# A change to a kernel

A Trainium2 kernel in raw Bass. Each change is traced through the code before it is run; then its result is given, and at the end why.

## The inputs

From the reference program:

~~~python
D_MODEL = 1024
BATCH = 1
SEQ = 256
DEPTH = 2
D_FF = 2816
NORM_EPS = 1e-6
N_BRANCH = 4
GDN_HEADS = 4
GDN_DK = 64
GDN_DV = 64
GDN_CONV = 4
GDN_CHUNK = 64
S5_GROUPS = 16
S5_GROUP_WIDTH = 16
S5_STATE = 64
S5_WIDTH = S5_GROUPS * S5_GROUP_WIDTH
LRU_WIDTH = 256
LRU_BLOCKS = 4
LRU_BLOCK_WIDTH = LRU_WIDTH // LRU_BLOCKS
LRU_CONV = 4
LRU_C = 8.0
RET_HEADS = 4
RET_DK = 64
RET_DV = 64
RET_CHUNK = 128
ROPE_BASE = 10000.0
BRANCH_WIDTH = 256
IN_SPLITS = (
    GDN_HEADS * (2 * GDN_DK + GDN_DV),
    GDN_HEADS * GDN_DV,
    GDN_HEADS,
    GDN_HEADS,
    S5_WIDTH,
    LRU_WIDTH,
    LRU_WIDTH,
    RET_HEADS * RET_DK,
    RET_HEADS * RET_DK,
    RET_HEADS * RET_DV,
    RET_HEADS * RET_DV,
    N_BRANCH * D_MODEL,
)
N_IN = sum(IN_SPLITS)
kernel_name = "hybrid_gdn_s5_rglru_retnet_macaron"
F32 = jnp.float32
~~~

The reference program's inputs, by name, type and shape:

~~~text
x: float32 [1, 256, 1024]
positions: int32 [1, 256]
ffn1_norm: float32 [2, 1024]
ffn1_w_gate: float32 [2, 1024, 2816]
ffn1_w_up: float32 [2, 1024, 2816]
ffn1_w_down: float32 [2, 2816, 1024]
mix_norm: float32 [2, 1024]
w_in: float32 [2, 1024, 6920]
gdn_conv_w: float32 [2, 4, 768]
gdn_a_log: float32 [2, 4]
gdn_dt_bias: float32 [2, 4]
gdn_norm_w: float32 [2, 64]
s5_lambda_re: float32 [2, 16, 64]
s5_lambda_im: float32 [2, 16, 64]
s5_b_re: float32 [2, 16, 64, 16]
s5_b_im: float32 [2, 16, 64, 16]
s5_c_re: float32 [2, 16, 16, 64]
s5_c_im: float32 [2, 16, 16, 64]
s5_d: float32 [2, 16, 16]
s5_log_dt: float32 [2, 16]
s5_w_glu: float32 [2, 256, 256]
s5_b_glu: float32 [2, 256]
lru_conv_w: float32 [2, 4, 256]
lru_conv_b: float32 [2, 256]
lru_w_a: float32 [2, 4, 64, 64]
lru_b_a: float32 [2, 256]
lru_w_i: float32 [2, 4, 64, 64]
lru_b_i: float32 [2, 256]
lru_lambda: float32 [2, 256]
ret_norm_w: float32 [2, 256]
w_branch: float32 [2, 4, 256, 1024]
w_out: float32 [2, 1024, 1024]
ffn2_norm: float32 [2, 1024]
ffn2_w_gate: float32 [2, 1024, 2816]
ffn2_w_up: float32 [2, 1024, 2816]
ffn2_w_down: float32 [2, 2816, 1024]
final_norm: float32 [1024]
~~~

## The kernel

This version passes the check below. Parts that the changes do not touch are left out, as marked.

~~~python
import math
import numpy as np
import concourse.bass as bass
from concourse import mybir
from contextlib import ExitStack
F32 = mybir.dt.float32
F32R = mybir.dt.float32r
ALU = mybir.AluOpType
ACT = mybir.ActivationFunctionType
P = 128
SEQ, DM, DFF, DEPTH = 256, 1024, 2816, 2
KD = DM // P
# ... lines 13 to 23 left out
TWO_PI = 2.0 * math.pi
ROUND = 12582912.0
GRID = 384.0
PI_C = [float(np.float32(x)) for x in (6.28125, 0.0019350051879882812, 3.0199159819567e-07)]
PI_SAFE = 3.1415925
SIN_SCALE = 6.283185
PCOLS = {}
_at = 0
for _name, _n in [("n1", 8), ("nm", 8), ("n2", 8), ("gconv", 24), ("dtb", 1), ("alog", 1), ("gnorm", 1),
                  ("lre", 8), ("lim", 8), ("ldt", 8), ("s5d", 2), ("bglu", 2), ("lconv", 8), ("lcb", 2),
                  ("lba", 2), ("lbi", 2), ("lam", 2), ("rnorm", 2), ("sbr", 256), ("sbi", 256),
                  ("scr", 256), ("sci", 256), ("wglu", 512), ("wa", 256), ("wi", 256)]:
    PCOLS[_name] = (_at, _at + _n)
    _at += _n
NPAR = _at
NORMS = PCOLS["gconv"][0]
CCOLS = {}
_at = 0
for _name, _n in [("ident", 128), ("one", 1), ("freq", 1), ("fnorm", 8), ("bo", 128), ("incl", 128),
                  ("lev", 128 * LEVELS), ("perm", 128), ("rmask", 4 * 256)]:
    CCOLS[_name] = (_at, _at + _n)
    _at += _n
NCST = _at
EARLY = CCOLS["bo"][0]
PROJ = ["ba", "qkv0", "qkv1", "qkv2", "lx", "ly", "su", "z", "rq", "rk", "rg", "rv"]
SLAB = 53152
DOWN_K = [(0, 8), (8, 15), (15, 22)]
def _pieces():
    out = []
    def pair(name):
        out.extend([(f"{name}.0", 8, None), (f"{name}.1", 8, name)])
    def first_two(a, b):
        out.extend((f"{name}.{o}", 8, name if o else None) for o in range(2) for name in (a, b))
    def ffn(f):
        first_two(f"gu{f}_0", f"gu{f}_1")
        for m in range(2, MF):
            pair(f"gu{f}_{m}")
        for j in range(4):
            for o in range(2):
                for n, (a, b) in enumerate(DOWN_K):
                    if j == 3:
                        unit = f"dn{f}_3{'ab'[o]}" if n == 2 else None
                    else:
                        unit = f"dn{f}_{j}" if (o, n) == (1, 2) else None
                    out.append((f"dn{f}_{j}.{3 * o + n}", b - a, unit))
    ffn(1)
    for name in PROJ:
        if name == "ba":
            out.append(("ba.0", 8, "ba"))
        else:
            pair(name)
    for i in range(16):
        pair(f"g{i}")
    for m in range(KD):
        out.append((f"mg{m}.0", 8, f"mg{m}b"))
    first_two("wo0", "wo1")
    pair("wo2")
    out.extend([("wo3.0", 8, "wo3a"), ("wo3.1", 8, "wo3b")])
    ffn(2)
    return out
PIECES = _pieces()
NP = len(PIECES)
PIECE_INDEX = {name: i for i, (name, _, _) in enumerate(PIECES)}
UNIT_PIECES = {}
for _i, (_name, _, _) in enumerate(PIECES):
    UNIT_PIECES.setdefault(_name.split(".")[0], []).append(_i)
UNIT_ORDER = list(UNIT_PIECES)
STREAM = PIECES[RAW_SLOTS:] + PIECES[:RAW_SLOTS]
PIECE_AT = {}
_at = 0
for _name, _n, _ in STREAM:
    PIECE_AT[_name] = _at
    _at += P * P * _n
BY_POOL = [i for i, (_n, _, _) in enumerate(PIECES)
           if _n.startswith("mg") or _n in [f"g{_k}.1" for _k in range(11, 16)] + ["wo0.0", "wo1.0"]]
BY_DVE = [i for i in range(len(PIECES)) if i not in BY_POOL]
MAIN = ([(f"gu1_{m}", "dve") for m in range(MF)] + [(f"dn1_{j}", "dve") for j in ("0", "1", "2", "3a", "3b")]
        + [("invm", "dve")] + [(n, "act") for n in PROJ] + [(f"g{i}", "act") for i in range(16)]
        + [(f"mg{m}{ab}", "dve") for m in range(KD) for ab in "ab"] + [(f"wo{i}", "dve") for i in ("0", "1", "2", "3a", "3b")]
        + [(f"gu2_{m}", "dve") for m in range(MF)] + [(f"dn2_{j}", "dve") for j in ("0", "1", "2", "3a", "3b")])
# ... lines 104 to 113 stand in the diff
           ("ws1", "dve"), ("oi1", "act"), ("su1", "dve"), ("sc2", "dve"), ("sc3", "dve"),
           ("ws2", "dve"), ("oi2", "act"), ("su2", "dve"), ("ro", "act"),
           ("ws3", "dve"), ("oi3", "act"), ("glu", "act"), ("rm", "dve"),
           ("oa0", "dve"), ("oa1", "dve"), ("gs", "act"), ("rv2", "act")])
class Now:
    layer = 0
class Units:
    def __init__(self, order, banks):
        self.order, self.banks = [(layer, name, engine) for layer in range(DEPTH) for name, engine in order], banks
        self.index = {(layer, name): i for i, (layer, name, _) in enumerate(self.order)}
        self.names = {name for name, _ in order}
    def at(self, name):
        return self.index[Now.layer, name]
    def bank(self, name):
        return self.banks[self.at(name) % len(self.banks)]
    def ready(self, name):
        return self.at(name) + 1
    def up_to(self, i):
        return sum(1 for _, _, engine in self.order[:i + 1] if engine == self.order[i][2])
    def previous(self, name):
        i = self.at(name) - len(self.banks)
        return (self.order[i][2], self.up_to(i)) if i >= 0 else None
    def taken(self, name):
        return self.up_to(self.at(name))
PER_LAYER = {"xf": KD - 1, "xh": 3 * KD, "scaled": 2 * KD, "gated": 2 * MF, "inverse": 2, "inv_copied": 2, "hh": 2 * MF, "hidden": 2 * MF, "squares": 15, "sums": 3, "rms": 3, "inv_rms": 3, "normed_dve": KD // 2, "normed_pool": KD // 2, "lowc": 2 * LEVELS, "sum_high": KD, "summed": KD, "merged": KD, "s5s": NST, "s5x": NST, "s5y": NST, "pool": NST}
def trunk(nc, weights, params, consts, positions, x_in, y_out):
    ctx = ExitStack()
    with ctx:
        base = -(-nc.sbuf_base // 32) * 32
        ctx.enter_context(nc.sbuf_tensor("slab", [P, SLAB + 8], F32))
        place = {"": 0}
        def sb(name, cols, dt=F32, over=None, skip=0):
            if over is None:
                place[name] = place[""]
                place[""] += -(-cols // 8) * 8
                assert place[""] <= SLAB, place[""]
            else:
                place[name] = place[over] + skip
            return nc.alloc_sbuf_tensor_at(name, [P, cols], dt, offset=base + 4 * place[name])
        def two(name, n=2, t=SEQ, dt=F32, over=None, skip=0):
            return sb(name, n * t, dt, over, skip)[:].rearrange("p (k t) -> p k t", k=n)
        x = sb("x", KD * SEQ)[:].rearrange("p (k t) -> p k t", k=KD)
        raw = sb("raw", RAW_SLOTS * SLOT)
        whi, wlo = sb("whi", SLOTS * SLOT, F32R), sb("wlo", SLOTS * SLOT, F32R)
        cst = sb("cst", NCST)
        par = sb("par", NPAR)
        sb("before_xh", 16)
        xh = two("xh", KD, dt=F32R)
        wide = sb("wide", 32 * SEQ)[:].rearrange("p (k t) -> p k t", k=32)
        hh = two("hh", MF, dt=F32R, over="wide")
        gates = wide
        griffin = wide[:, 30:32, :]
        cosE = wide[:, 22:30, :]
        sinE = sb("sinE", 8 * SEQ)[:].rearrange("p (k t) -> p k t", k=8)
        qkvp = two("qkvp", 6, SEQ + 3)
        qkv = two("qkv", 6)
        zz, su, ly = two("zz"), two("su"), two("ly")
        lxp = two("lxp", 2, SEQ + 3)
        ret = two("ret", 8)
        rq, rk, rg, rv = (ret[:, 2 * i:2 * i + 2, :] for i in range(4))
        flat8 = two("flat8", 8)
        brh = sb("brh", 8 * SEQ, F32R, over="flat8")[:].rearrange("p (n k t) -> p n k t", n=NB, k=2)
        sb("before_xl", 32)
        xl = two("xl", KD, dt=F32R)
        big = sb("big", 24 * SEQ)
        hl = two("hl", MF, dt=F32R, over="big")
        def mats(i):
            return big[:, i * 8 * P:i * 8 * P + 4 * P].rearrange("p (h t j c) -> p h t j c", h=2, t=2, j=2)
        dec, attn, low, mt = (mats(i) for i in (0, 1, 2, 5))
        mxy = big[:, 24 * P:32 * P].rearrange("p (h c) -> p h c", h=2)
        mx, my = (big[:, 24 * P:32 * P].rearrange("p (h n t j c) -> p h n t j c", h=2, n=2, t=2, j=2)[:, :, n] for n in range(2))
        chunks = [slice(0, 64), slice(64, P)]
        lowc = [big[:, c:c + 4 * P].rearrange("p (h t j c) -> p h t j c", h=2, t=2, j=2) for c in (512, 1536, 4096, 4608, 5632, 0)]
        flat = lambda m: m.rearrange("p h t j c -> p h (t j c)")
        kbe, kdec, vb = (qkvp[:, 2 * i:2 * i + 2, 3:] for i in range(3))
        uu = big[:, 22 * SEQ:24 * SEQ].rearrange("p (k t) -> p k t", k=2)
        wT = big[:, 8 * SEQ:10 * SEQ].rearrange("p (k t) -> p k t", k=2)
        state = big[:, 10 * SEQ:11 * SEQ].rearrange("p (t c) -> p t c", t=2)
        egb, qdec = two("egb"), two("qdec")
# ... lines 193 to 209 left out
        main = Units(MAIN, psum[0:3])
        side = Units(SIDE, psum[3:7])
# ... lines 212 to 214 left out
        once = {n: nc.alloc_semaphore(n) for n in (
            "small_loads", "masks", "position_load", "x_load", "x_load2", "tables_load", "pre_dve", "remainders",
            "squares_in", "squares_added", "sums_in", "rms_in", "inv_in", "pre_act", "pre_pool", "fin_dve", "fin_pe", "stored",
            "raw0", "raw1", "raw2", "high", "low_dve", "low_pool", "part", "main", "main_dve", "main_act", "side", "side_dve", "side_act", *PER_LAYER)}
        per_layer = {}
        def S(name):
            if name in once:
                return once[name]
            if (Now.layer, name) not in per_layer:
                per_layer[Now.layer, name] = nc.alloc_semaphore(f"{name}_{Now.layer}")
            return per_layer[Now.layer, name]
# ... lines 226 to 315 left out
        def tensor_layer(pe):
# ... lines 317 to 447 left out
            if not Now.layer:
                pe.wait_ge(once["small_loads"], 16)
                keep_busy(24)
            ffn(1, 0)
            keep_busy(3)
            pe.wait_ge(*since("inv_rms", 1))
            inverse_norms("m")
            first_two(["ba", "qkv0"], norm_tile, 7)
            for unit in PROJ[2:8]:
                pair(unit)
            pe.wait_ge(S("par"), 16)
            pe.wait_ge(once["tables_load"], 16)
            pe.wait_ge(S("lru_conv"), 1)
            xc = tmpA
            for unit, wname in (("lr", "wa"), ("li", "wi")):
                ps = side_bank(unit)
                for t in range(2):
                    last = mm(ps[:, t * SEQ:(t + 1) * SEQ], par_(wname, t * P, (t + 1) * P), xc[:, t, :], start=True, stop=True)
                last.then_inc(S("side"), 1)
            pair("rq")
            pair("rk")
            for unit, q0, ev in (("l2q", 0, 1), ("l2k", 2, 2)):
                pe.wait_ge(S("qk_sq"), ev)
                ps = side_bank(unit)
                for t in range(2):
                    last = mm(ps[:, t * SEQ:(t + 1) * SEQ], bo, mx_sq[:, q0 + t, :], start=True, stop=True)
                last.then_inc(S("side"), 1)
            pair("rg")
            pe.wait_ge(S("rows"), 1)
            ps = side_bank("rowt")
            for j in range(2):
                last = nc.tensor.transpose(ps[:, j * P:(j + 1) * P], rows[:, j * P:(j + 1) * P], ident)
            last.then_inc(S("side"), 1)
            ps, tiles = main_bank("rv"), [piece("rv.0"), piece("rv.1")]
            for j in range(2):
                c = slice(j * P, (j + 1) * P)
                for k in range(KD):
                    wh, wl = (w.rearrange("p (k o) m -> p k (o m)", o=2)[:, k % 4, :] for w in tiles[k // 4])
                    last = product(ps[:, j * SEQ:(j + 1) * SEQ], (xh[:, k, c], xl[:, k, c]), (wh, wl), k == 0, k == KD - 1)
                    if (j, k) == (1, 3):
                        last.then_inc(S("part"), 1)
            last.then_inc(S("main"), 1)
            def gate(i):
                pair(f"g{i}")
            ps = side_bank("eb")
            for t in range(2):
                for hp in range(2):
                    h = 2 * t + hp
                    last = mm(ps[64 * hp:64 * hp + 64, t * SEQ:(t + 1) * SEQ], ident[0:32, h:h + 1].to_broadcast([32, 64]), rows[0:32], start=True, stop=True)
            last.then_inc(S("side"), 1)
            gate(0)
            pe.wait_ge(S("k_normed"), 1)
            for unit, q0 in (("ktr", 2), ("vtr", 4)):
                ps = side_bank(unit)
                for j in range(2):
                    for t in range(2):
                        last = nc.tensor.transpose(ps[:, j * 256 + t * P:j * 256 + (t + 1) * P], qkv[:, q0 + t, j * P:(j + 1) * P], ident)
                last.then_inc(S("side"), 1)
            def over_all(unit, row, hp):
                ps = side_bank(unit)
                for t in range(2):
                    h = 2 * t + hp
                    for n, r in enumerate(chunks):
                        last = mm(halves(ps[r, t * P:(t + 1) * P]), ident[row:row + 32, row + h:row + h + 1].to_broadcast([32, 64]),
                                  rows[row:row + 32].rearrange("p (j n c) -> p j n c", j=2, n=2)[:, :, n, :], start=True, stop=True)
                last.then_inc(S("side"), 1)
            def against_k(unit, q0, hp):
                ps = side_bank(unit)
                r = slice(64 * hp, 64 * hp + 64)
                for t in range(2):
                    for j in range(2):
                        o = (t * 2 + j) * 64
                        for n, out in enumerate(chunks):
                            c = slice(j * P + 64 * n, j * P + 64 * n + 64)
                            last = mm(ps[out, o:o + 64], qkv[r, 2 + t, c], qkv[r, q0 + t, c], start=True, stop=True)
                last.then_inc(S("side"), 1)
            over_all("gb0", 0, 0)
            over_all("gb1", 0, 1)
            gate(1)
            against_k("kk0", 2, 0)
# ... lines 528 to 542 stand in the diff
                o = ybank[q:q + 32, (s // 4) * SEQ:(s // 4 + 1) * SEQ]
# ... lines 544 to 550 stand in the diff
                        pe.wait_ge(S("y_first"), hp + 1)
                    else:
                        pe.wait_ge(*since("lowc", 2 * lv + hp + 1))
                    if lv == 1:
                        pe.wait_ge(S("side_act"), side.taken(f"t{hp}_0"))
                    if lv > 1:
                        pe.wait_ge(S("side_dve"), side.taken(f"xy{hp}_{lv - 1}"))
                    ps = side_bank(f"t{hp}_{lv}")
                    for i in range(4):
                        t, j = i // 2, i % 2
                        for r in chunks:
                            a, b = (my[r, hp, t, j, :], ident[r, r]) if lv == 0 else (lowc[lv][r, hp, t, j, :], mx[r, hp, t, j, :])
                            last = mm(ps[r, i * 64:(i + 1) * 64], a, b, start=True, stop=True)
                    last.then_inc(S("side"), 1)
                    half(f"g{4 + lv}", hp)
                    if lv:
                        pe.wait_ge(S("side_act"), side.taken(f"t{hp}_{lv}"))
                    for n in LEVEL_UNITS[lv]:
                        ps = side_bank(f"{n}{hp}_{lv}")
                        for o, a, b in ((0, my, mt), (256, mt, my)) if n == "xy" else ((256, mt, my),):
                            for i in range(4):
                                t, j = i // 2, i % 2
# ... lines 573 to 584 stand in the diff
                        ps = side_bank(unit)
                        for t in range(2):
                            last = mm(ps[:, t * SEQ:(t + 1) * SEQ], cst_("perm"), src[:, t, :], start=True, stop=True)
                        last.then_inc(S("side"), 1)
            gate(10)
            pe.wait_ge(S("side_dve"), side.taken(f"ty1_{LEVELS - 1}"))
            ps = side_bank("u")
            for h in range(NH):
                t, hp = h // 2, h % 2
                for j in range(2):
                    o = j * 256 + h * DH
                    for r in chunks:
                        last = mm(ps[r, o:o + DH], my[r, hp, t, j, :], vb[r, j, h * DH:(h + 1) * DH], start=True, stop=True)
            last.then_inc(S("side"), 1)
            for n, r in enumerate(chunks):
                ps = side_bank(f"w{n}")
                for i in range(4):
                    t, j = i // 2, i % 2
                    for hp in range(2):
                        h = 2 * t + hp
                        last = mm(ps[64 * hp:64 * hp + 64, i * 64:(i + 1) * 64], kbe[r, j, h * DH:(h + 1) * DH], my[r, hp, t, j, :], start=True, stop=True)
                last.then_inc(S("side"), 1)
            def state_up(n):
                j, r = n // 2, slice(64 * (n % 2), 64 * (n % 2) + 64)
                if n == 0:
                    pe.wait_ge(S("side_act"), side.taken("u"))
                else:
                    pe.wait_ge(S("side_dve"), side.taken(f"ws{n}"))
                ps = side_bank(f"su{n}")
                for t in range(2):
                    last = mm(ps[:, t * P:(t + 1) * P], kdec[r, j, t * P:(t + 1) * P], uu[r, j, t * P:(t + 1) * P], start=True, stop=True)
                last.then_inc(S("side"), 1)
            def from_state(n):
                r0 = 64 * (n % 2)
                c = slice(64 * n, 64 * n + 64)
                pe.wait_ge(S("side_dve"), side.taken(f"su{n - 1}"))
                pe.wait_ge(S("side_act"), side.taken("w1"))
                ps = side_bank(f"ws{n}")
                for t in range(2):
                    last = mm(ps[r0:r0 + 64, t * P:(t + 1) * P], wT[:, t, c], state[:, t, :], start=True, stop=True)
                last.then_inc(S("side"), 1)
                ps = side_bank(f"oi{n}")
                for t in range(2):
                    last = mm(ps[:, t * 64:(t + 1) * 64], state[:, t, :], qdec[:, t, c], start=True, stop=True)
                last.then_inc(S("side"), 1)
            def scores(h):
                t, r = h // 2, slice(64 * (h % 2), 64 * (h % 2) + 64)
                ps = side_bank(f"sc{h}")
                mm(ps[:, 0:SEQ], rk[r, t, 0:P], rq[r, t, :], start=True, stop=True)
                mm(ps[:, SEQ:384], rk[r, t, P:SEQ], rq[r, t, P:SEQ], start=True, stop=True).then_inc(S("side"), 1)
            def means(unit, src):
                ps = side_bank(unit)
                for t in range(2):
                    last = mm(ps[:, t * SEQ:(t + 1) * SEQ], bo, src[:, t, :], start=True, stop=True)
                last.then_inc(S("side"), 1)
            half("g11", 0)
            state_up(0)
            pe.wait_ge(S("rotated"), 2)
            scores(0)
            scores(1)
            half("g11", 1)
            from_state(1)
            state_up(1)
            scores(2)
            scores(3)
            half("g12", 0)
            from_state(2)
            state_up(2)
            pe.wait_ge(S("side_dve"), side.taken("sc3"))
            ps = side_bank("ro")
            for h in range(NH):
                t, q = h // 2, 64 * (h % 2)
                v = slice(h * DH, (h + 1) * DH)
                mm(ps[q:q + 64, t * SEQ:(t + 1) * SEQ], rv[:, 0, v], scm[:, h, 0:SEQ], start=True, stop=False)
                last = mm(ps[q:q + 64, t * SEQ + P:(t + 1) * SEQ], rv[:, 1, v], scm[:, h, SEQ:384], start=False, stop=True)
            last.then_inc(S("side"), 1)
            half("g12", 1)
            from_state(3)
            pe.wait_ge(S("s5g"), 1)
            ps = side_bank("glu")
# ... lines 665 to 671 left out
            pe.wait_ge(S("side_dve"), side.taken("ws3"))
            for n, r in enumerate(chunks):
                ps = side_bank(f"oa{n}")
                for i in range(4):
                    t, j = i // 2, i % 2
                    for hp in range(2):
                        h = 2 * t + hp
                        last = mm(ps[64 * hp:64 * hp + 64, i * 64:(i + 1) * 64], uu[r, j, h * DH:(h + 1) * DH], attn[r, hp, t, j, :], start=True, stop=True)
# ... lines 680 to 686 left out
            gate(14)
            gate(15)
# ... lines 689 to 704 left out
        def scalar_layer(act):
# ... lines 706 to 719 left out
            def ahead(unit):
                split_to(last_piece(unit) + 3)
# ... lines 722 to 779 left out
            def silus(f, ms):
                for m in ms:
                    ahead(f"gu{f}_{m}")
# ... lines 783 to 836 left out
            act.wait_ge(S("main"), main.ready("ba"))
            A(tmpB[:, 0, :], main.bank("ba")[:, 0:SEQ], ACT.Identity, bias=par_("dtb")).then_inc(S("main_act"), 1)
            act.wait_ge(S("main_act"), main.taken("ba"))
# ... lines 840 to 845 left out
            def first_taps(i):
                act.wait_ge(S("main_act"), main.taken(f"qkv{i}"))
# ... lines 848 to 850 left out
            for i in range(3):
                ahead(f"qkv{i}")
                act.wait_ge(S("main"), main.ready(f"qkv{i}"))
                A(qkvp[:, 2 * i:2 * i + 2, 3:], halves(main.bank(f"qkv{i}")[:]), ACT.Identity).then_inc(S("main_act"), 1)
# ... lines 855 to 862 left out
            def copied(unit, dst):
                ahead(unit)
                act.wait_ge(S("main"), main.ready(unit))
                A(dst, halves(main.bank(unit)[:]), ACT.Identity).then_inc(S("main_act"), 1)
            first_taps(2)
            copied("lx", lxp[:, :, 3:])
            act.wait_ge(S("main_act"), main.taken("lx"))
# ... lines 870 to 873 left out
            copied("su", su)
            ahead("z")
# ... lines 876 to 878 left out
            act.wait_ge(S("main_act"), main.taken("z"))
# ... lines 880 to 883 left out
            ahead("rq")
            for unit, dst, hb in (("lr", tmpB, hba), ("li", tmpD, hbi)):
                act.wait_ge(S("side"), side.ready(unit))
# ... lines 887 to 895 left out
            ahead("rg")
            for unit, dst in (("l2q", mx_sq[:, 0:2, :]), ("l2k", mx_sq[:, 2:4, :])):
                act.wait_ge(S("side"), side.ready(unit))
# ... lines 899 to 902 left out
            ahead("rv")
            act.wait_ge(S("gelu_in"), 1)
            A(tmpD, tmpD, ACT.Tanh, scale=GELU_C).then_inc(S("gelu_t"), 1)
            act.wait_ge(S("side"), side.ready("rowt"))
            A(rowT, halves(side.bank("rowt")[:, 0:SEQ]), ACT.Identity).then_inc(S("side_act"), 1)
            copied("rv", rv)
            def gate(i):
                ahead(f"g{i}")
                act.wait_ge(S("main"), main.ready(f"g{i}"))
                if i == 11:
                    act.wait_ge(*since("s5x", 8))
                if i == 15:
                    act.wait_ge(S("branch2"), 1)
                A(gates[:, 2 * i:2 * i + 2, :], halves(main.bank(f"g{i}")[:]), ACT.Tanh, scale=0.5).then_inc(S("main_act"), 1)
            ahead("g0")
            act.wait_ge(S("side"), side.ready("eb"))
            A(egb, halves(side.bank("eb")[:]), ACT.Exp).then_inc(S("side_act"), 1)
            gate(0)
            ahead("g1")
            for hp in range(2):
                act.wait_ge(S("side_dve"), side.taken(f"gb{hp}"))
                A(flat(dec)[:, hp, :], flat(dec)[:, hp, :], ACT.Exp).then_inc(S("dec"), 1)
            gate(1)
            act.wait_ge(S("griffin"), 1)
            A(brh[:, 2], griffin, ACT.Copy).then_inc(S("branch_high"), 1)
            gate(2)
            gate(3)
            for lv in range(LEVELS):
                for hp in range(2):
                    act.wait_ge(S("side"), side.ready(f"t{hp}_{lv}"))
                    A(flat(mt if lv else mx)[:, hp, :], side.bank(f"t{hp}_{lv}")[:, 0:256], ACT.Identity).then_inc(S("side_act"), 1)
                    split_to(last_piece(f"g{4 + lv}") + 2 + hp)
                gate(4 + lv)
            gate(10)
            act.wait_ge(S("s5gin"), 1)
            A(tmpE, tmpE, ACT.Tanh, scale=GELU_C).then_inc(S("s5gt"), 1)
            act.wait_ge(S("side"), side.ready("u"))
            A(uu, halves(side.bank("u")[:]), ACT.Identity).then_inc(S("side_act"), 1)
            for n in range(2):
                act.wait_ge(S("side"), side.ready(f"w{n}"))
                A(of_chunk(wT, n), of_chunk_bank(f"w{n}"), ACT.Identity).then_inc(S("side_act"), 1)
            gate(11)
            def inter(n):
                act.wait_ge(S("side"), side.ready(f"oi{n}"))
                A(go[:, :, 64 * n:64 * n + 64], halves(side.bank(f"oi{n}")[:, 0:P]), ACT.Identity).then_inc(S("side_act"), 1)
            inter(1)
            ahead("g12")
# ... lines 950 to 952 left out
            act.wait_ge(S("side"), side.ready("ro"))
            A(tmpB, halves(side.bank("ro")[:]), ACT.Identity).then_inc(S("side_act"), 1)
            gate(12)
            inter(3)
            ahead("g13")
            act.wait_ge(S("side"), side.ready("glu"))
            A(tmpF[:, 0, :], side.bank("glu")[:, 0:SEQ], ACT.Tanh, scale=0.25, bias=hbg[:, 0:1])
            A(tmpF[:, 1, :], side.bank("glu")[:, SEQ:512], ACT.Tanh, scale=0.25, bias=hbg[:, 1:2]).then_inc(S("side_act"), 1)
            act.wait_ge(S("side_dve"), side.taken("rm"))
            A(tmpC, tmpB, ACT.Square).then_inc(S("ro_sq"), 1)
            act.wait_ge(S("side_dve"), side.taken("oa1"))
            A(tmpD, go, ACT.Square).then_inc(S("go_sq"), 1)
            act.wait_ge(S("side"), side.ready("gs"))
            A(tmpD, halves(side.bank("gs")[:]), ACT.Sqrt, bias=eps_col).then_inc(S("side_act"), 1)
            act.wait_ge(S("side"), side.ready("rv2"))
# ... lines 968 to 970 left out
            gate(13)
            ahead("g14")
            gate(14)
            gate(15)
# ... lines 975 to 983 left out
        def pool_layer(pool):
# ... lines 985 to 996 left out
            def level_blocks(lv):
                for hp in range(2):
                    pool.wait_ge(S("side_dve"), side.taken(f"qk{hp}" if lv + 1 == LEVELS else f"bb{hp}"))
# ... lines 1000 to 1039 left out
            pool.wait_ge(S("side_dve"), side.taken("su2"))
# ... lines 1041 to 1046 left out
        def vector_layer(dve):
# ... lines 1048 to 1059 left out
            def ahead(unit):
                split_to(last_piece(unit) + 3)
# ... lines 1062 to 1072 left out
            def normed(norm, wname):
                dve.wait_ge(S("main"), main.ready(f"inv{norm}"))
# ... lines 1075 to 1089 left out
            def up(f, ms):
                for m in ms:
                    ahead(f"gu{f}_{m}")
                    if m == 0:
                        dve.wait_ge(*since("inv_copied", f))
                    dve.wait_ge(S("main"), main.ready(f"gu{f}_{m}"))
# ... lines 1096 to 1104 left out
            def down(name, scale, low=None, between=None):
                for j in range(4):
# ... lines 1107 to 1110 left out
                    for unit, tiles in ((f"{name}{j}", slice(2 * j, 2 * j + 2)),) if j < 3 else ((f"{name}3a", slice(6, 7)), (f"{name}3b", slice(7, 8))):
# ... lines 1112 to 1114 left out
                        dve.wait_ge(S("main"), main.ready(unit))
# ... lines 1116 to 1282 left out
            ahead("qkv2")
# ... lines 1284 to 1286 left out
            ahead("lx")
            gw = lambda k, t: par_("gconv", 6 * k + t, 6 * k + t + 1)
            for k in range(1, 4):
# ... lines 1290 to 1295 left out
                if k == 1:
                    ahead("ly")
                if k == 2:
                    ahead("su")
            last.then_inc(S("conv"), 1)
            ahead("su")
# ... lines 1302 to 1308 left out
                    link(last)
            last.then_inc(S("lru_conv"), 1)
            ahead("z")
            dve.wait_ge(S("conv_t"), 1)
            V.scalar_tensor_tensor(qkv, qkvp[:, :, 3:], 1.0, qkv, ALU.add, ALU.mult).then_inc(S("silu_q"), 1)
            ahead("rq")
            dve.wait_ge(S("zt"), 1)
            V.scalar_tensor_tensor(zz, tmpE, 1.0, zz, ALU.add, ALU.mult)
            dve.wait_ge(S("side_act"), side.taken("li"))
            for t in range(2):
                last = V.tensor_scalar(tmpC[:, t, :], tmpB[:, t, :], 1.0, sp4[:, t:t + 1], ALU.add, ALU.mult)
            last.then_inc(S("log_a"), 1)
            dve.wait_ge(S("log_a"), 1)
            link(V.scalar_tensor_tensor(tmpB, tmpD, 1.0, xc, ALU.add, ALU.mult))
            dve.wait_ge(S("lru_t"), 1)
            V.scalar_tensor_tensor(tmpE, tmpF, 1.0, tmpE, ALU.add, ALU.mult).then_inc(S("lru_q"), 1)
            ahead("rk")
            dve.wait_ge(S("main_act"), main.taken("ly"))
            dve.wait_ge(S("lru_q"), 1)
            link(V.tensor_tensor(tmpD, ly, ly, ALU.mult))
            link(V.tensor_scalar(tmpD, tmpD, 0.044715, 1.0, ALU.mult, ALU.add))
            V.tensor_tensor(tmpD, tmpD, ly, ALU.mult).then_inc(S("gelu_in"), 1)
            ahead("rg")
            dve.wait_ge(S("lru_m"), 1)
            dve.wait_ge(S("lru_a"), 1)
            link(V.tensor_tensor(tmpB, tmpB, tmpE, ALU.mult))
            for t in range(2):
                last = V.tensor_tensor_scan(tmpF[:, t, :], tmpC[:, t, :], tmpB[:, t, :], 0.0, ALU.mult, ALU.add)
            link(last)
            dve.wait_ge(S("side_act"), side.taken("l2k"))
            V.reciprocal(mx_sq[:, 0:2, :], mx_sq[:, 0:2, :])
            ahead("rv")
            link(V.reciprocal(mx_sq[:, 2:4, :], mx_sq[:, 2:4, :]))
            V.scalar_tensor_tensor(qkv[:, 0:2, :], qkv[:, 0:2, :], 0.5 * DH ** -0.5, mx_sq[:, 0:2, :], ALU.mult, ALU.mult)
            V.scalar_tensor_tensor(qkv[:, 2:4, :], qkv[:, 2:4, :], 0.5, mx_sq[:, 2:4, :], ALU.mult, ALU.mult).then_inc(S("k_normed"), 1)
            dve.wait_ge(S("k_normed"), 1)
            split_to(piece_at("g1.0") + 1)
            dve.wait_ge(S("side"), side.ready("ktr"))
            dve.wait_ge(S("side_act"), side.taken("rowt"))
            def cols(r, j):
                return rowT[:, j, 32 * r:32 * r + 4].unsqueeze(2).to_broadcast([P, 4, DH])
            def heads(ap):
                return ap.rearrange("p (h d) -> p h d", h=4)
            for j in range(2):
                ps = side.bank("ktr")[:, j * 256:(j + 1) * 256]
                V.tensor_tensor(heads(kbe[:, j, :]), heads(ps), cols(2, j), ALU.mult)
                last = V.tensor_tensor(heads(kdec[:, j, :]), heads(ps), cols(3, j), ALU.mult)
            last.then_inc(S("side_dve"), 1)
            dve.wait_ge(S("side"), side.ready("vtr"))
            for j in range(2):
                ps = side.bank("vtr")[:, j * 256:(j + 1) * 256]
                last = V.scalar_tensor_tensor(heads(vb[:, j, :]), heads(ps), 0.5, cols(1, j), ALU.mult, ALU.mult)
            last.then_inc(S("side_dve"), 1)
            def branch(n, src):
                link(V.tensor_copy(brh[:, n], src))
                V.tensor_tensor(brl[n], src, r32(brh[:, n]), ALU.subtract).then_inc(S(f"branch{n}"), 1)
            split_to(piece_at("g1.1") + 1)
            dve.wait_ge(once["masks"], 4)
            for hp in range(2):
                ps = side.bank(f"gb{hp}")
                dve.wait_ge(S("side"), side.ready(f"gb{hp}"))
                for t in range(2):
                    for j in range(2):
                        o = (t * 2 + j) * 64
                        h = 2 * t + hp
                        last = V.tensor_scalar(dec[:, hp, t, j, :], ps[:, o:o + 64], rowT[:, j, h:h + 1], 0.0, ALU.subtract, ALU.min)
                last.then_inc(S("side_dve"), 1)
            dve.wait_ge(S("gelu_t"), 1)
            link(V.scalar_tensor_tensor(tmpD, tmpD, 1.0, ly, ALU.add, ALU.mult))
            V.scalar_tensor_tensor(griffin, tmpF, 0.5, tmpD, ALU.mult, ALU.mult).then_inc(S("griffin"), 1)
            dve.wait_ge(S("side_act"), side.taken("eb"))
            V.tensor_tensor(qdec, qkv[:, 0:2, :], egb, ALU.mult).then_inc(S("dve_q"), 1)
            ahead("g1")
            tj = lambda m, hp: m[:, hp].rearrange("p t j c -> p (t j) c")
            for hp in range(2):
                dve.wait_ge(S("dec"), hp + 1)
                link(V.tensor_tensor(tj(dec, hp), tj(dec, hp), over(incl, 4), ALU.mult))
                dve.wait_ge(S("side"), side.ready(f"kk{hp}"))
                V.tensor_tensor(flat(low)[:, hp, :], side.bank(f"kk{hp}")[:, 0:256], flat(dec)[:, hp, :], ALU.mult).then_inc(S("side_dve"), 1)
# ... lines 1388 to 1397 stand in the diff
                if s:
                    dve.wait_ge(*since("s5s", s))
                link(V.tensor_tensor(tmpA, ps, over(cosE[:, s, :], 2), ALU.mult))
                link(V.tensor_tensor(ps, ps, over(sinE[:, s, :], 2), ALU.mult))
                link(V.tensor_tensor(tmpA[:, 0, :], tmpA[:, 0, :], ps[:, 1, :], ALU.add))
                link(V.tensor_tensor(ps[:, 0, :], tmpA[:, 1, :], ps[:, 0, :], ALU.subtract))
                ss = scanned[s % 3]
                if s >= 3:
                    dve.wait_ge(*since("s5x", s - 2))
# ... lines 1407 to 1414 stand in the diff
                    for n in LEVEL_UNITS[lv]:
                        c = slice(0 if n == "xy" else 256, 512)
# ... lines 1417 to 1425 stand in the diff
                        dve.wait_ge(S("side"), side.ready(unit))
                        if i:
                            dve.wait_ge(S("rotated"), i)
                        V.tensor_tensor(tmpA, halves(side.bank(unit)[:]), over(ropes, 2), ALU.mult).then_inc(S("side_dve"), 1)
                        link(V.tensor_tensor(src, src, over(ropec, 2), ALU.mult))
                        dve.wait_ge(S("side_dve"), side.taken(unit))
                        V.tensor_tensor(src, src, tmpA, ALU.add).then_inc(S("rotated"), 1)
            dve.wait_ge(*since("s5y", 8))
            for t in range(2):
                last = V.scalar_tensor_tensor(su[:, t, :], su[:, t, :], par_("s5d", t, t + 1), ybank[:, t * SEQ:(t + 1) * SEQ], ALU.mult, ALU.add)
            link(last)
            link(V.tensor_tensor(tmpE, su, su, ALU.mult))
            link(V.tensor_scalar(tmpE, tmpE, 0.044715, 1.0, ALU.mult, ALU.add))
            V.tensor_tensor(tmpE, tmpE, su, ALU.mult).then_inc(S("s5gin"), 1)
            def state_up(n):
                ps = side.bank(f"su{n}")
                dve.wait_ge(S("side"), side.ready(f"su{n}"))
                for t in range(2):
                    for hp in range(2):
                        r, c = slice(64 * hp, 64 * hp + 64), slice(64 * hp, 64 * hp + 64)
                        pc = slice(t * P + 64 * hp, t * P + 64 * hp + 64)
                        if n == 0:
                            if t == 0 and hp == 0:
                                dve.wait_ge(S("state_zero"), 1)
                            last = V.tensor_copy(state[r, t, c], ps[r, pc])
                        else:
                            last = V.scalar_tensor_tensor(state[r, t, c], state[r, t, c], egb[r, t, 64 * n + 63:64 * n + 64], ps[r, pc],
                                                          ALU.mult, ALU.add)
                last.then_inc(S("side_dve"), 1)
            def values(n):
                r, j = slice(64 * (n % 2), 64 * (n % 2) + 64), n // 2
                dve.wait_ge(S("side"), side.ready(f"ws{n}"))
                V.tensor_tensor(uu[r, j, :], uu[r, j, :], side.bank(f"ws{n}")[r, 0:256], ALU.subtract).then_inc(S("side_dve"), 1)
            def masked(h):
                dve.wait_ge(S("side"), side.ready(f"sc{h}"))
                mask = cst_("rmask", SEQ * h, SEQ * (h + 1))
                V.tensor_tensor(scm[:, h, 0:SEQ], side.bank(f"sc{h}")[:, 0:SEQ], mask, ALU.mult)
                V.tensor_tensor(scm[:, h, SEQ:384], side.bank(f"sc{h}")[:, SEQ:384], mask[:, 0:P], ALU.mult).then_inc(S("side_dve"), 1)
            ahead("g10")
            ahead("g11")
            state_up(0)
            masked(0)
            masked(1)
            values(1)
            state_up(1)
            masked(2)
            masked(3)
            dve.wait_ge(S("s5gt"), 1)
            V.scalar_tensor_tensor(tmpE, tmpE, 1.0, su, ALU.add, ALU.mult).then_inc(S("s5g"), 1)
            ahead("g12")
            values(2)
            state_up(2)
            dve.wait_ge(S("rgt"), 1)
            link(V.scalar_tensor_tensor(rg, tmpA, 1.0, rg, ALU.add, ALU.mult))
            values(3)
            dve.wait_ge(S("side_act"), side.taken("ro"))
            dve.wait_ge(S("side"), side.ready("rm"))
            V.tensor_tensor(tmpB, tmpB, halves(side.bank("rm")[:]), ALU.subtract).then_inc(S("side_dve"), 1)
            dve.wait_ge(S("side_act"), side.taken("oi3"))
            for j in range(2):
                dve.wait_ge(S("side"), side.ready(f"oa{j}"))
                ps = of_chunk_bank(f"oa{j}")
                if j == 0:
                    V.tensor_copy(go[:, :, 0:64], ps[:, :, 0, :])
                    V.tensor_tensor(go[:, :, P:P + 64], go[:, :, P:P + 64], ps[:, :, 1, :], ALU.add).then_inc(S("side_dve"), 1)
                else:
                    V.tensor_tensor(of_chunk(go, 1), of_chunk(go, 1), ps, ALU.add).then_inc(S("side_dve"), 1)
            ahead("g13")
            dve.wait_ge(S("side_act"), side.taken("glu"))
            dve.wait_ge(S("s5g"), 1)
            link(V.scalar_tensor_tensor(tmpF, tmpF, 1.0, tmpE, ALU.add, ALU.mult))
            V.tensor_scalar(tmpF, tmpF, 0.25, None, ALU.mult).then_inc(S("s5_done"), 1)
            dve.wait_ge(S("side_act"), side.taken("gs"))
            link(V.reciprocal(tmpD, tmpD))
            link(V.tensor_tensor(go, go, tmpD, ALU.mult))
            link(V.scalar_tensor_tensor(go, go, gnh, zz, ALU.mult, ALU.mult))
            branch(0, go)
            ahead("g14")
            dve.wait_ge(S("side_act"), side.taken("rv2"))
# ... lines 1505 to 1510 left out
            ahead("g15")
            gbr = gates.rearrange("p (n m) t -> p n m t", n=NB)
            dve.wait_ge(S("main_act"), main.taken("g15"))
# ... lines 1514 to 1524 left out
            for m in range(KD):
                ahead(f"mg{m}")
                if m >= 2:
                    dve.wait_ge(*since("summed", m - 1))
                for ab, t in enumerate(gated(m)):
                    unit = f"mg{m}{'ab'[ab]}"
                    dve.wait_ge(S("main"), main.ready(unit))
# ... lines 1532 to 1592 left out
def _weight_pieces(a, l):
# ... lines 1594 to 1610 left out
    col = {n: w[:, offs[i]:offs[i + 1]] for i, n in enumerate(["qkv", "z", "b", "a", "su", "lx", "ly", "rq", "rk", "rv", "rg", "g"])}
# ... lines 1612 to 1618 left out
    for n in ("z", "su", "lx", "ly", "rq", "rk", "rg"):
# ... lines 1620 to 1633 left out
    this, after = _weight_pieces(a, l), _weight_pieces(a, (l + 1) % DEPTH)
# ... lines 1635 to 1729 left out
~~~

## The check

Each version is built for the chip and then run in the instruction-level simulator with its race detector on. The run must end, and the outputs must be finite and agree with the reference within bounds. A version can fail by a data race, a semaphore race, a deadlock, NaN or inf, wrong values, a read of memory that it has not written, or a refusal by the build. The simulator fills memory that was never written with NaN and refuses most reads of bytes that still belong to an earlier tile.

## Change 1, to the kernel above

~~~diff
--- before.py
+++ after.py
@@ -104,10 +104,10 @@
 LEVEL_UNITS = [()] + [("xy",)] * (LEVELS - 2) + [("ty",)]
 SIDE = ([("lr", "act"), ("li", "act"), ("l2q", "act"), ("l2k", "act"), ("rowt", "act"), ("eb", "act"),
          ("ktr", "dve"), ("vtr", "dve")]
-        + [(n, "dve") for n in ("gb0", "gb1", "kk0", "bb0", "kk1", "bb1", "qk0", "qk1")]
+        + [(n, "dve") for n in ("gb0", "gb1", "kk0", "bb0", "kk1", "bb1", "pq0", "pq1", "qk0", "qk1")]
         + [u for lv in range(LEVELS) for u in
            ([u for hp in range(2) for u in [(f"t{hp}_{lv}", "act")] + [(f"{n}{hp}_{lv}", "dve") for n in LEVEL_UNITS[lv]]]
-            + [(f"pq{s}", "dve") for s in ([2 * lv, 2 * lv + 1] if lv < 4 else [])]
+            + [(f"pq{s}", "dve") for s in ([2 * lv + 2, 2 * lv + 3] if lv < 3 else [])]
             + ([("rotq", "dve"), ("rotk", "dve")] if lv == 4 else []))]
         + [("u", "act"), ("w0", "act"), ("w1", "act"),
            ("su0", "dve"), ("sc0", "dve"), ("sc1", "dve"),
@@ -528,15 +528,18 @@
             over_all("bb0", 32, 0)
             against_k("kk1", 2, 1)
             over_all("bb1", 32, 1)
-            gate(2)
-            against_k("qk0", 0, 0)
-            against_k("qk1", 0, 1)
-            gate(3)
             def s5_in(s):
                 ps = side_bank(f"pq{s}")
                 r, c = slice(32 * (s % 4), 32 * (s % 4) + 32), (s // 4) * P
                 mm(ps[:, 0:SEQ], par_("sbr", c, c + P)[r], su[r, s // 4, :], start=True, stop=True)
                 mm(ps[:, SEQ:512], par_("sbi", c, c + P)[r], su[r, s // 4, :], start=True, stop=True).then_inc(S("side"), 1)
+            pe.wait_ge(S("main_act"), main.taken("su"))
+            s5_in(0)
+            s5_in(1)
+            gate(2)
+            against_k("qk0", 0, 0)
+            against_k("qk1", 0, 1)
+            gate(3)
             def s5_out(s):
                 pe.wait_ge(*since("s5x", s + 1))
                 q = 32 * (s % 4)
@@ -544,7 +547,6 @@
                 xs = turned[s % 4]
                 mm(o, par_("scr", s * 32, s * 32 + 32), xs[:, 0, :], start=True, stop=False, tile_position=(0, q))
                 mm(o, par_("sci", s * 32, s * 32 + 32), xs[:, 1, :], start=False, stop=True, tile_position=(0, q)).then_inc(S("s5y"), 1)
-            pe.wait_ge(S("main_act"), main.taken("su"))
             for lv in range(LEVELS):
                 for hp in range(2):
                     if lv == 0:
@@ -573,12 +575,12 @@
                                 for r in chunks:
                                     last = mm(ps[r, o + i * 64:o + (i + 1) * 64], a[r, hp, t, j, :], b[r, hp, t, j, :], start=True, stop=True)
                         last.then_inc(S("side"), 1)
-                    if hp == 0 and lv >= 2:
-                        s5_out(2 * lv - 4)
-                        s5_out(2 * lv - 3)
-                if lv < 4:
-                    s5_in(2 * lv)
-                    s5_in(2 * lv + 1)
+                    if hp == 0 and 1 <= lv <= 4:
+                        s5_out(2 * lv - 2)
+                        s5_out(2 * lv - 1)
+                if lv < 3:
+                    s5_in(2 * lv + 2)
+                    s5_in(2 * lv + 3)
                 if lv == 4:
                     pe.wait_ge(S("main_act"), main.taken("rv"))
                     for unit, src in (("rotq", rq), ("rotk", rk)):
@@ -1388,10 +1390,6 @@
                 dve.wait_ge(S("side_dve"), side.taken(f"kk{hp}"))
                 dve.wait_ge(S("side"), side.ready(f"bb{hp}"))
                 V.tensor_tensor(flat(low)[:, hp, :], side.bank(f"bb{hp}")[:, 0:256], flat(low)[:, hp, :], ALU.mult).then_inc(S("side_dve"), 1)
-            ahead("g2")
-            for hp in range(2):
-                dve.wait_ge(S("side"), side.ready(f"qk{hp}"))
-                V.tensor_tensor(flat(attn)[:, hp, :], side.bank(f"qk{hp}")[:, 0:256], flat(dec)[:, hp, :], ALU.mult).then_inc(S("side_dve"), 1)
             def s5_state(s):
                 ps = halves(side.bank(f"pq{s}")[:])
                 dve.wait_ge(S("side"), side.ready(f"pq{s}"))
@@ -1407,8 +1405,14 @@
                 mag = sm["mag"][:, s:s + 1].to_broadcast([P, SEQ])
                 V.tensor_tensor_scan(ss[:, 1, :], mag, ps[:, 0, :], 0.0, ALU.mult, ALU.add).then_inc(S("side_dve"), 1)
                 V.tensor_tensor_scan(ss[:, 0, :], mag, tmpA[:, 0, :], 0.0, ALU.mult, ALU.add).then_inc(S("s5s"), 1)
+            ahead("g2")
             dve.wait_ge(S("tables"), 2)
+            s5_state(0)
+            for hp in range(2):
+                dve.wait_ge(S("side"), side.ready(f"qk{hp}"))
+                V.tensor_tensor(flat(attn)[:, hp, :], side.bank(f"qk{hp}")[:, 0:256], flat(dec)[:, hp, :], ALU.mult).then_inc(S("side_dve"), 1)
             ahead("g3")
+            s5_state(1)
             for lv in range(LEVELS):
                 for hp in range(2):
                     split_to(last_piece(f"g{4 + lv}") + 2 + hp)
@@ -1417,9 +1421,9 @@
                         unit = f"{n}{hp}_{lv}"
                         dve.wait_ge(S("side"), side.ready(unit))
                         V.tensor_tensor(mxy[:, hp, c], mxy[:, hp, c], side.bank(unit)[:, c], ALU.subtract).then_inc(S("side_dve"), 1)
-                if lv < 4:
-                    s5_state(2 * lv)
-                    s5_state(2 * lv + 1)
+                if lv < 3:
+                    s5_state(2 * lv + 2)
+                    s5_state(2 * lv + 3)
                 if lv == 4:
                     dve.wait_ge(*since("s5s", NST))
                     for i, (unit, src) in enumerate((("rotq", rq), ("rotk", rk))):
~~~

### Trace

1. Hunks in order.
   - `SIDE`: `pq0`, `pq1` move ahead of `qk0`, `qk1`. Later `pq` pairs follow levels 0 to 2. This alters bank indices and counts.
   - PE: `s5_in(0)`, `s5_in(1)` and the `su` wait move above `gate(2)`. They read `su` and `par` and write two side banks.
   - PE: the old `su` wait is removed.
   - PE level loop: `s5_out` runs at levels 1 to 4, and `s5_in` of states 2 to 7 at levels 0 to 2.
   - DVE: `ahead("g2")` and the `qk` block leave their old place.
   - DVE: the new order is `ahead("g2")`, the `tables` wait, `s5_state(0)`, `qk0`, `qk1`, `ahead("g3")`, `s5_state(1)`.
   - DVE level loop: `s5_state` of 2 to 7 at levels 0 to 2.

2. Side numbering, layer 0. Indices: `lr`0 `li`1 `l2q`2 `l2k`3 `rowt`4 `eb`5 `ktr`6 `vtr`7 `gb0`8 `gb1`9 `kk0`10 `bb0`11 `kk1`12 `bb1`13 `pq0`14 `pq1`15 `qk0`16 `qk1`17 `t0_0`18 `t1_0`19 `pq2`20 `pq3`21. `Units(SIDE, psum[3:7])` has four banks, so `pq0` and `t0_0` share psum[5], and `pq1` and `t1_0` share psum[6]. `up_to` counts list entries of the same engine: `bb1` is 8, `pq0` 9, `pq1` 10, `qk0` 11, `qk1` 12.

3. Does PE issue match the list? PE issues `bb1`, `pq0`, `pq1`, then `gate(2)`, `qk0`, `qk1`, `gate(3)`, `t0_0`, `t1_0`, `pq2`, `pq3`. At level 1 it issues `t0_1`, `xy0_1`, `t1_1`, `xy1_1`, `pq4`, `pq5`; after level 2, `pq6`, `pq7`. The `side` increments agree with `ready`, which is index plus one. This closes.

4. Does the order of DVE increments match? The printed loop gives `kk0`, `bb0`, `kk1`, `bb1`, so the count is 8. Then `s5_state(0)` increments on its first scan, giving 9. The `qk` loop gives 10 for `qk0` and 11 for `qk1`. `s5_state(1)` gives 12. The list assigns `pq1` 10, `qk0` 11, `qk1` 12. So `side_dve` at 10 means that `qk0` was evacuated, while `pq1` is untouched.

5. Who uses the count 10? `previous("t1_0")` is index 19 − 4 = 15, `pq1`, and returns `("dve", 10)`. The body of `side_bank` is left out, but this is the value the class supplies for the bank's release. PE may therefore start `t1_0` in psum[6] once `qk0` is evacuated. DVE still has `qk1`, the weight splitting of `ahead("g3")`, and all of `s5_state(1)`. That last reads `halves(side.bank("pq1")[:])` and rewrites it in place: `V.tensor_tensor(ps, ps, over(sinE[:, s, :], 2), ALU.mult)`, then a subtract into `ps[:, 0, :]`. `t1_0` writes columns 0 to 255 of the same bank, with `start=True`.

6. Could another wait order `t1_0` behind `s5_state(1)`? Candidates on PE:
   - `pe.wait_ge(S("y_first"), hp + 1)`: its producer is not printed. No increment of it stands in the printed DVE code around `s5_state`; Pool's printed prerequisites for block levels below the last are `bb0`, `bb1`.
   - `half("g4", 0)` between `t0_0` and `t1_0`: it needs pieces of `g4`. `ahead("g3")` splits to `last_piece("g3") + 3`, which reaches into `g4` before `s5_state(1)` begins. The next DVE split comes after `s5_state(1)`, but it targets `last_piece("g4") + 2`.
   - Main banks: `g4` reuses the bank of `g1`, released by ACT, which in the printed lines does not wait on `s5s` or `pq1`.
   - `qk1`'s `side` increment is PE's own.
   None of these orders the access.

7. What would the collision be? PE writing psum[6] while VectorE reads or writes it is an access pair on one bank and the same quadrants. The Trainium skill's PSUM page says that TensorE and VectorE on one bank × quadrant at once raise `PSUM_COLLISION`, with no arbitration. Even without overlap in time, `s5_state(1)` could read the `t1_0` products in place of the `pq1` input. The pair is unordered either way.

8. Are the other counts off harmfully? `t0_0` needs 9, which is truly `pq0`. `pq2` reuses the bank of `qk0` and waits 11, which comes after `qk0` (10): safe. `pq3` reuses the bank of `qk1` and waits 12, after `qk1`: safe. Pool's `side.taken("qk0")` is 11 and `taken("qk1")` 12, both no earlier than the real evacuations. From `pq2` on, DVE follows the list again: 13, 14, and so on. Only `pq1` is released early.

9. Could a hang come first? `s5_out(0)`, `s5_out(1)` at level 1 wait `s5x` 1 and 2; their DVE sources are `s5_state(0)` and `s5_state(1)`, both before the level loop. `s5_out(6)`, `s5_out(7)` at level 4 wait `s5x` 8, and states 6 and 7 are issued on DVE after level 2. `s5_state(3)` waits `s5x` 1, which comes from state 0. Pool's interleaving is left out, so only the printed waits are shown free of a cycle.

10. Are the moved reads sound? `su` is covered by `main.taken("su")`, which moved along with `s5_in`. `sbr` and `sbi` follow the earlier `S("par")` wait. `sinE` follows the `tables` wait, which still precedes `s5_state(0)`. `tmpA` as `xc` was last read by DVE in an op under `link`, whose increment DVE itself waits for, and PE's reads ended before `li` was taken. `attn` and `dec` are not touched by `s5_state`. These close.

11. Weighing: the order `pq0`, `qk0`, `qk1`, `pq1` on DVE contradicts the list order, so the release of psum[6] for `t1_0` is met by the wrong evacuation. The missing order exists on every schedule, whatever the timing. All increments of `side_dve` stay in one engine's order, so the semaphore itself is not raced. The forecast is a data race on the PSUM bank between PE's `t1_0` and VectorE's `s5_state(1)`, ahead of any wrong values it would cause.

Verdict before the run: it fails with a data race (chance of passing: 5 in 100).

### Result

The version failed with a data race.

~~~text
PsumBankConflict: PSUM bank conflict (core 0): PE WRITE(bank6) and the earlier DVE READ(bank6) both use PSUM bank 6, partitions 0-31, and nothing orders them: the earlier instruction is DVE instruction #389 and engine PE is only synchronized with DVE instructions through #383.
Prior Instruction I-2071 : DVE TensorScalarPtr wait:S[dve_0]>=104 out=[dt.float32@tmpD_80_set+256:[[512, 128], [1, 256]]] in=[dt.float32@small_87_set+25:[[176, 128], [0, 256]], 0, dt.float32@bank6_set:[[512, 128], [1, 256]]] op0=AluOpType.mult reverse0=False op1=AluOpType.add reverse1=False apply_transpose=False is_tensor_scalar_addr=False is_scalar_tensor_tensor=True is_tensor_tensor_scan=True negate_second_output=False  update:S[side_dve]++1
Current Instruction I-9048 :  PE Matmult wait:S[side_dve]>=10 out=[dt.float32@bank6_set:[[512, 64], [1, 64]]] in=[dt.float32@cst_53_set:[[2314, 64], [1, 64]], dt.float32@big_71_set+3840:[[6144, 64], [1, 64]]] start_tensor_calc=True stop_tensor_calc=True tile_size=(64, 64) tile_position=(0, 0) 
~~~

## Why change 1 failed

Another version passed the same check. Against the failing version:

~~~diff
--- before.py
+++ after.py
@@ -1408,11 +1408,11 @@
             ahead("g2")
             dve.wait_ge(S("tables"), 2)
             s5_state(0)
+            s5_state(1)
             for hp in range(2):
                 dve.wait_ge(S("side"), side.ready(f"qk{hp}"))
                 V.tensor_tensor(flat(attn)[:, hp, :], side.bank(f"qk{hp}")[:, 0:256], flat(dec)[:, hp, :], ALU.mult).then_inc(S("side_dve"), 1)
             ahead("g3")
-            s5_state(1)
             for lv in range(LEVELS):
                 for hp in range(2):
                     split_to(last_piece(f"g{4 + lv}") + 2 + hp)
~~~

The rule comes from the kernel's own class: `previous` turns the unit four places back in `SIDE` into a per-engine count, so DVE must increment `side_dve` in list order. The list gives `pq0` 9, `pq1` 10, `qk0` 11, `qk1` 12. The changed DVE code runs `s5_state(0)`, the `qk` loop, then `s5_state(1)`, so the tenth increment comes from `qk0`.

`t1_0` has index 19 and reuses the bank of index 15, `pq1`: `psum[6]`. Its matmul carries `S[side_dve]>=10`, met once `qk0` is evacuated. The message's prior instruction is the scan of `s5_state(1)` that reads `ps[:, 0, :]` in bank6. Its operand `big` + 3840 is `my` for `hp` 1: 3072 + 512 + 256. The scan is the fifth printed op of `s5_state(1)`. If the waits and links add no instructions, those ops are #385 to #389, so #383 lies before all of them. Whether #383 is `qk0` itself or a later weight split of `ahead("g3")` that `half("g4", 0)` waits for cannot be told, because `split_to` and `half` are left out.

The repair puts `s5_state(1)` directly after `s5_state(0)`, ahead of the `qk` loop. Count 10 is then `pq1`'s release: a cure.

A chip would be exposed too: nothing orders the pair, and the PSUM page says TensorE writing and VectorE reading one bank × quadrant at once raises `PSUM_COLLISION` and spoils data. Even without overlap, the scan could read `t1_0`'s products (not run).

The trace in hindsight. The forecast was right, by the right cause. Steps 4 and 5 decided it: count 10 belongs to `pq1` in the list and to `qk0` on DVE, and `t1_0` waits for 10. The message confirms both bank6 and the value 10.

No step that the forecast rests on is false. Step 9 is loose in one number: by `since("s5x", s + 1)`, `s5_out(6)` waits for 7 and only `s5_out(7)` for 8, which changes nothing there.

Step 6 rested partly on left-out lines: the producer of `y_first`, and the bodies of `split_to` and `half`. The message settles that doubt, since PE is synchronized with DVE only through #383. Step 5 took the body of `side_bank` from the class, and the printed wait confirms it. The gap of six instructions neither shows nor excludes the weight splitting that step 5 placed between `qk1` and `s5_state(1)`. Step 9's freedom from deadlock remains shown only for printed waits.

To carry over. When a change reorders units whose bank release is a per-engine count taken from a list, number the consuming engine's actual increments and compare them one by one with that list. Then check the next user of every bank whose count differs.
